# A change to a kernel

A Trainium2 kernel in raw Bass for eight cores. Each change is traced through the code before it is run; then its result is given, and at the end why.

## The inputs

From the reference program:

~~~python
D_MODEL = 1024
BATCH = 1
SEQ = 512
DEPTH = 1
MEM_LEN = 256
MIX_W = D_MODEL // 2
N_BRANCH = 4
CONV_W = MIX_W
CONV_K = 31
DN_HEADS = 4
DN_HEAD_DIM = MIX_W // DN_HEADS
DN_CONV_K = 4
DN_CHUNK = 64
GM_W = MIX_W
GM_GROUPS = 4
GM_CHUNK = 128
POOL_W = MIX_W
POOL_WINDOWS = (2, 4, 8, 16)
POOL_GROUPS = len(POOL_WINDOWS)
XA_HEADS = 4
XA_HEAD_DIM = D_MODEL // XA_HEADS
FFN_W = 4 * D_MODEL
IN_W = 2 * CONV_W + 4 * MIX_W + 2 * DN_HEADS + 2 * GM_W + POOL_W + N_BRANCH * D_MODEL
kernel_name = 'hybrid_gated_conv_deltanet_gmlp_pool_trunk'
_drawn_inputs = setup_inputs
def setup_inputs(seed: int = 0) -> dict:
    key = jax.random.key(seed)
    ks = jax.random.split(key, 40)
    f32 = jnp.float32
    L, D = DEPTH, D_MODEL
    nrm = lambda i, shape, scale: jax.random.normal(ks[i], shape, f32) * scale
    gain = lambda i, shape: 1.0 + 0.1 * jax.random.normal(ks[i], shape, f32)
    dt = jnp.exp(jax.random.uniform(ks[10], (L, DN_HEADS), f32) * (np.log(0.1) - np.log(0.001))
                 + np.log(0.001))
    return {
        'x': nrm(0, (BATCH, SEQ, D), 1.0),
        'mem': nrm(1, (BATCH, MEM_LEN, D), 1.0),
        'norm_mix': gain(2, (L, D)),
        'w_in': nrm(3, (L, D, IN_W), D ** -0.5),
        'conv_a_w': nrm(4, (L, CONV_K, CONV_W), CONV_K ** -0.5),
        'conv_a_b': nrm(5, (L, CONV_W), 0.02),
        'ln_a_g': gain(6, (L, CONV_W)),
        'ln_a_b': nrm(7, (L, CONV_W), 0.02),
        'dn_conv_w': nrm(8, (L, DN_CONV_K, 3 * MIX_W), DN_CONV_K ** -0.5),
        'dn_a_log': jnp.log(jax.random.uniform(ks[9], (L, DN_HEADS), f32, 1.0, 16.0)),
        'dn_dt_bias': dt + jnp.log(-jnp.expm1(-dt)),
        'dn_norm_g': gain(11, (L, DN_HEAD_DIM)),
        'gm_ln_g': gain(12, (L, GM_W)),
        'gm_ln_b': nrm(13, (L, GM_W), 0.02),
        'gm_ws': nrm(14, (L, GM_GROUPS, GM_CHUNK, GM_CHUNK), GM_CHUNK ** -0.5),
        'gm_bs': gain(15, (L, GM_GROUPS, GM_CHUNK)),
        'pool_w': nrm(16, (L, POOL_GROUPS, POOL_W // POOL_GROUPS, POOL_W // POOL_GROUPS),
                      (POOL_W // POOL_GROUPS) ** -0.5),
        'pool_scale': gain(17, (L, POOL_W)),
        'w_branch': nrm(18, (L, N_BRANCH, MIX_W, D), MIX_W ** -0.5),
        'w_out': nrm(19, (L, D, D), D ** -0.5),
        'norm_xa': gain(20, (L, D)),
        'norm_mem': gain(21, (L, D)),
        'xa_wq': nrm(22, (L, D, D), D ** -0.5),
        'xa_wkv': nrm(23, (L, D, 2 * D), D ** -0.5),
        'xa_wo': nrm(24, (L, D, D), D ** -0.5),
        'norm_mlp': gain(25, (L, D)),
        'mlp_w1': nrm(26, (L, D, FFN_W), D ** -0.5),
        'mlp_w2': nrm(27, (L, FFN_W, D), FFN_W ** -0.5),
        'norm_f': gain(28, (D,)),
    }
def setup_inputs(seed=0):
    import zlib
    import numpy as np
    out = dict(_drawn_inputs(seed))
    spreads = {}
    factors = {'conv_a_b': 4.802,
     'ln_a_b': 8.0,
     'gm_ln_g': 2.718,
     'gm_ln_b': 8.0,
     'norm_xa': 6.385,
     'norm_mem': 4.121}
    for name, (base, spread) in spreads.items():
        noise = np.random.default_rng([zlib.crc32(name.encode()), seed]).standard_normal(out[name].shape)
        drawn = base * np.exp(spread * noise) if base else spread * noise
        out[name] = __import__('jax').numpy.asarray(drawn.astype(out[name].dtype))
    for name, factor in factors.items():
        out[name] = (out[name] * factor).astype(out[name].dtype)
    return out
~~~

## The kernel

This version passes the check below. Parts that the changes do not touch are left out, as marked.

~~~python
from contextlib import ExitStack
import numpy as np
import concourse.bass as bass
from concourse import mybir
NCORES = 8
P = 128
D = 1024
SEQ = 512
T = 512
OWN = SEQ // NCORES
MEM = 256
KT = D // P
NC = T // P
MIX = D // 2
# ... lines 15 to 17 left out
FFN = 4 * D
HIST = 32
HALF = 512
# ... lines 21 to 26 left out
RING = 11
SLABS = [("kv", 8), ("conv", 8), ("pool_vg", 8), ("q", 4), ("u_dgate", 8), ("gate_p", 8), ("gate_c", 8),
         ("gate_a", 8), ("proj_p", 4), ("proj_c", 4), ("gate_o", 8), ("proj_a", 4), ("proj_o", 4),
         ("out", 8), ("xq", 8), ("xk", 8), ("xv", 8), ("xo", 8), ("w1", 32), ("w2", 32)]
FIRST = {}
_at = 0
for _name, _n in SLABS:
    FIRST[_name] = _at
    _at += _n
NU = _at // 2
def end(name, slabs=None):
    return (FIRST[name] + (dict(SLABS)[name] if slabs is None else slabs)) // 2
LENT = [(RING - 1 + end("kv"), RING - 1 + end("kv")),
        (RING + end("kv"), end("gate_o") - 1),
        (RING + 1 + end("pool_vg"), end("xk", 4) - 1),
        (RING + 2 + end("gate_c", 4), None),
        (RING + 3 + end("gate_c", 6), None),
        (RING + 3 + end("proj_c", 2), None),
        (RING + 4 + end("gate_o", 2), None), (RING + 5 + end("gate_o", 2), None),
        (RING + 5 + end("proj_a"), None), (RING + 6 + end("proj_a"), None),
        (RING + 7 + end("proj_a"), None)]
PLACES = RING + len(LENT)
PLACE = []
_order, _filled, _last = list(range(RING)), [0] * PLACES, [None] * PLACES
for _u in range(NU):
    _new = [RING + n for n, (first, _) in enumerate(LENT) if first == _u]
    if _new:
        _order = _new + _order
    while _order[0] >= RING and LENT[_order[0] - RING][1] is not None and _u > LENT[_order[0] - RING][1]:
        _order.pop(0)
    _p = _order.pop(0)
    _order.append(_p)
    PLACE.append((_p, _filled[_p], _last[_p]))
    _filled[_p], _last[_p] = _filled[_p] + 1, _u
# ... lines 61 to 66 stand in the diff
for _names in ("ms_mm rstd_mm bd_mm bd_t gam_mm", "pool_sum_mm pool_w_mm mix_mm qsum_mm attn_mm",
               "a_t q_t c_t a_back a_norm_t o_t"):
    for _n, _name in enumerate(_names.split()):
        NTH[_name] = _n + 1
PIECES = {name: 2 * n for n, name in enumerate("merged norm_xa xq attn norm_mlp".split())}
GATE_BANK = (0, 1, 0, 0)
PROJ_BANK = (1, 0, 1, 1)
COLS = {}
_at = 0
for _name, _n in [("norm_mix", 8), ("norm_mem", 8), ("norm_xa", 8), ("norm_mlp", 8), ("conv_w", 4 * TAPS), ("conv_b", 4),
                  ("ln_a_g", 4), ("ln_a_b", 4), ("dn_w", 48), ("pool_s", 4), ("eps6", 1), ("eps5", 1),
                  ("gm_bias", 4), ("wbd", 8 * KT)]:
    COLS[_name] = _at
    _at += _n
NCOLS = _at
ROWS = {}
_at = 0
for _name, _n in [("a_log", 4), ("dt_bias", 4), ("gm_g", MIX), ("gm_b", MIX), ("dn_g", P)]:
    ROWS[_name] = _at
    _at += _n
NROWS = _at
CONST = {}
_at = 0
for _name, _n in [("ident", P), ("tri", P), ("mask", P), ("causal", OWN), ("parity", 2),
                  ("pool", 8 * OWN), ("fold", P)]:
    CONST[_name] = _at
    _at += _n
NCONST = _at
def trunk(nc, wall, x_t, x_own, mem_d, cols_d, rows_d, const_d, ws_d, pool_w_d, norm_f_d, out):
    with ExitStack() as ctx:
        def sb(name, shape):
            return ctx.enter_context(nc.sbuf_tensor(name, shape, F32))
        def sem(name):
            return ctx.enter_context(nc.semaphore(name))
        ring = sb("ring", [P, RING, 2 * D])
# ... lines 102 to 109 left out
        resid, norm_f = rows[:, 8:8 + HALF], rows[:, 8 + HALF:8 + D]
        wbd, bd_rows = sb("wbd", [P, KT, 8]), sb("bd_rows", [P, P])
        with ExitStack() as early:
            split = lambda name, shape: early.enter_context(nc.sbuf_tensor(name, shape, F32R))
            x_hi, x_lo = split("x_hi", [P, KT, T]), split("x_lo", [P, KT, T])
            w_hi, w_lo = split("w_hi", [P, SPLITS, D]), split("w_lo", [P, SPLITS, D])
        mem_buf = sb("mem_buf", [P, 2, 2 * D])
        sig = sb("sig", [P, 5, HALF])
        merged = sb("merged", [P, HALF])
        branch_t = sb("branch_t", [P, 4, MT, OWN])
        lhs = sb("lhs", [P, 2, HALF])
# ... lines 121 to 136 left out
        late_ring = sb("late_ring", [P, 3, 2 * D])
        places = ([ring[:, n, :] for n in range(RING)] + [buf[:, 3, :], mem_buf[:, 1, :], buf[:, 0, :], buf[:, 6, :], buf[:, 4, :]]
                  + [buf[:, n, :] for n in (2, 5, 3)] + [late_ring[:, n, :] for n in range(3)])
        ps = ctx.enter_context(nc.psum_tensor("ps", [P, 8, HALF], F32))
# ... lines 141 to 144 left out
        ident, tri, mask, fold = (const[:, CONST[n]:CONST[n] + P] for n in ("ident", "tri", "mask", "fold"))
# ... lines 146 to 160 left out
        def piece(ap, i):
            return ap[:, i * 2 * P:(i + 1) * 2 * P]
# ... lines 163 to 168 left out
            return [(slice(at, at + n), slice(at + n, at + 2 * n)) for at in range(0, P, 2 * n)]
        k_z, v_feat = feats(0), feats(0)
        k_feat = feats(1)
        k_dec = mats(2)
        y_m = mats(3)
        v_z = feats(5)
        x_c, y_c = (buf[:, 4, n * HALF:(n + 1) * HALF].rearrange("p (h c t) -> p h c t", h=HEADS, c=NC) for n in range(2))
        solved = buf[:, 4, HALF:D].rearrange("p (r k) -> p r k", k=16)
        prod, solved_t = buf[:, 4, D:D + HALF], buf[:, 4, D + HALF:2 * D]
        x_q64 = buf[0:64, 4, D:2 * D].rearrange("p (h c t) -> p h c t", h=HEADS, c=NC)
        v_tok = mats(5)
        a_m = mats(6)
        xin = buf[:, 5:7, :].rearrange("p a (k t) -> p (a k) t", t=T)
        x_sq = buf[:, 2:4, :].rearrange("p a (k t) -> p (a k) t", t=T)
        mem = mem_buf[:, 0, :].rearrange("p (m d) -> p m d", m=2)
        mem_t = mem_buf[:, 1, :].rearrange("p (k m) -> p k m", k=KT)
        qk, qk_t = (buf[:, k, :].rearrange("p (g d) -> p g d", g=2) for k in (0, 1))
        pm, pm_t = qk, qk_t
        probs, probs_t, attn_out, attn_out_t = (sig[:, n, :] for n in range(4))
        x_q, x_q_t = (h_last[:, 4 * n:4 * n + 4, :].rearrange("p k t -> p (k t)") for n in range(2))
        hidden = buf[:, 1, :].rearrange("p (n c) -> p n c", n=4)
        hidden_t = buf[:, 0, :].rearrange("p (n c) -> p n c", n=4)
        junk, mem_junk = rstd, sig[:, 2:4, :].rearrange("p n t -> p (n t)")
        a_gate, silu_gate, u_gelu = sig[:, 4, :], merged, merged
        beta, g_col, gam, egl, egam = (small[:, n, :] for n in range(5))
        k_r, k_std, b_r, b_r2, kbe, kd = (small[:, n, :] for n in range(5, 11))
        s_exp, s_abs = small[:, 11, :], small[:, 12, :]
        q_std, o_sum, o_std, stat = (small[:, n, :] for n in range(13, 17))
        tok_rstd = small[:, 16, 8:8 + NC]
# ... lines 198 to 204 stand in the diff
        names = ("piece_t branch_tr branch_mm small_mm w_hi w_lo x_hi x_lo wbd_ready res_ready res_sq res_sum "
                 "res_root r_ready h_lhs pair_act pair_dve pair_tr pair_t_act pair_t_dve ln_var ln_root "
                 "cols_in const_in rows_in late_in mem_in out_sent x_squared sq_sum ms_root ms_ready h_gain ones_ready h_ready kv_taken "
                 "k_conv v_conv k_silu k_sq v_silu bd_rows g_step bd_act rows_mm dec_pre "
                 "dec_ready dec_exp pool_made k_root k_t k_dec gram_mm a_ready a_diag solved x0 v_t v_tok lv_t "
                 "lv_masked lv_p lv_y x_q64_t x_q64 a2_sig a_tok a_feat a_norm a_branch kv_even z_copied "
                 "p_ready vg_gelu vn_ready c_ready c_feat q_conv q_silu q_sq qsum q_root attn_ready "
                 "u_gelu dg_silu sig_ready proj_taken ks_mm rhs_ready u_mm u_ready s_mm s_ready o_mm o_sq "
                 "o_root q_dec o_ready o_feat memsq mem_root mem_ready mem_tt mem_t merged_ready lhs_ready "
                 "xq_ready xq_feat score_mm neg_max exp_done probs_ready probs_tr probs_t pm_mm ao_mm ao_ready "
                 "ao_feat_act ao_feat_dve relu sq_ready hid_tr hid_feat y_out y_out_act").split()
        s = {n: sem(n) for n in names}
        block = ctx.enter_context(nc.Block())
        @block.sync
# ... lines 219 to 225 stand in the diff
            lent_free = [(s["sq_sum"], 1), (unit_done, end("kv")), (s["v_t"], HEADS), (s["lv_t"], 2 * HEADS),
                         (s["lv_p"], 2 * HEADS), (s["s_mm"], 2 * (NC - 1)),
                         (s["u_mm"], 2 * NC), (s["u_mm"], 2 * NC)] + [(s["branch_tr"], NTH["o_t"])] * 3
            for u in range(1, NU):
                place, _, before = PLACE[u]
                if before is not None:
# ... lines 232 to 241 stand in the diff
            sp.wait_ge(s["y_out"], 1)
            sp.dma_start(piece(out, 0), piece(merged, 0)).then_inc(s["out_sent"], 16)
            sp.wait_ge(s["out_sent"], 32)
        @block.tensor
        def _(pe):
            t = nc.tensor
            def tile_of(name, k):
                n = FIRST[name] + k
                return places[PLACE[n // 2][0]][:, n % 2 * D:n % 2 * D + D]
# ... lines 251 to 259 stand in the diff
                if (FIRST[name] + k) % 2:
                    ins.then_inc(unit_done, 1)
            def transposes(bank, src, n, width=P, at=0, part=slice(0, P)):
                for j in range(n):
                    last = t.transpose(ps[0:P, bank, at + j * width:at + (j + 1) * width], src[part, j * P:(j + 1) * P],
                                       ident[part, part])
                return last
            def halves(bank, left, w, first, last):
                for e in range(2):
                    ins = t.matmul(ps[e * 64:e * 64 + 64, bank, :], left, w[:, e * HALF:(e + 1) * HALF], start=first,
                                   stop=last)
                return ins
            def product(name, bank, left, count=KT, skip=0, kts=None, pieces=None):
                for k in range(count) if kts is None else kts:
                    if pieces and k in (0, 2):
                        pe.wait_ge(pieces[0], pieces[1] + k // 2 + 1)
                    w = slab(name, skip + k)
                    ins = halves(bank, left(k), w, k == 0, k == count - 1)
                    used(name, skip + k, ins)
            own = lambda k: h_last[:, k, OWN:P]
            def gate(b, name, kts):
                if kts[0] == 0:
                    if b == 0:
                        pe.wait_ge(s["z_copied"], 4)
                    elif b == 1:
                        pe.wait_ge(s["u_gelu"], 1)
                        pe.wait_ge(s["dg_silu"], 1)
                    elif b == 2:
                        pe.wait_ge(s["sig_ready"], 1)
# ... lines 289 to 300 left out
            def low(n):
# ... lines 302 to 305 left out
                ins.then_inc(unit_done if n % 2 else s["kv_even"], 1)
# ... lines 307 to 329 left out
            for c in range(NC):
                ins = t.matmul(ps[:, 6, c * P:(c + 1) * P], tok_rstd[:, c:c + 1].to_broadcast([P, P]), ident, start=True,
# ... lines 332 to 335 left out
            for k in range(KT):
                for c in range(NC):
                    ins = t.matmul(ps[32 * c:32 * c + 8, 4, 0:P], wbd[:, k, :], xin[:, k, c * P:(c + 1) * P],
# ... lines 339 to 343 left out
            t.transpose(ps[:, 5, 0:P], bd_rows[:, :], ident).then_inc(s["small_mm"], 1)
# ... lines 345 to 369 left out
            def conv(batch):
                for k in batch:
                    own_rows(slab("conv", k), k, 0, both=2)
# ... lines 373 to 389 left out
            def pool_vg(batch):
                for k in batch:
                    own_rows(slab("pool_vg", k)[:, 0:HALF], k, 2)
                for k in batch:
                    t.matmul(ps[:, 3, :], h_last[:, k, :], tile_of("pool_vg", k)[:, HALF:D], start=k == 0, stop=k == KT - 1)
                if batch[0] == 0:
                    pe.wait_ge(s["a_tok"], 1)
                for k in batch:
                    used("pool_vg", k, hist_rows(tile_of("pool_vg", k)[:, 0:HALF], k, 1))
            def with_history(bank, src):
                for j in range(2):
                    t.transpose(own_part(ps[:, bank, :], j), src[:, j * P:(j + 1) * P], ident)
                return t.transpose(hist_part(ps[:, bank, :]), src[:, 2 * P:3 * P], ident)
# ... lines 403 to 413 left out
            def q_own():
                pe.wait_ge(s["a_feat"], 1)
                for k in range(4):
                    w = slab("q", k)
                    for e in range(2):
                        own_rows(w[:, e * HALF:(e + 1) * HALF], 2 * k + e, 0)
            def q_history():
                pe.wait_ge(s["z_copied"], 2)
                for k in range(4):
                    for e in range(2):
                        ins = hist_rows(tile_of("q", k)[:, e * HALF:(e + 1) * HALF], 2 * k + e, 1)
# ... lines 425 to 466 left out
            def a_tokens():
                pe.wait_ge(pool_step, 2 * TAPS)
                pe.wait_ge(s["c_feat"], 1)
                for f in range(4):
                    ins = t.transpose(ps[0:64, 3, f * P:(f + 1) * P], a_conv[:, f, :], ident)
# ... lines 472 to 478 left out
            def level_products(lv, n):
                for h in range(HEADS):
# ... lines 481 to 483 left out
                    for c in range(NC):
                        for first, second in halves_of(n):
                            right = y_m[second, h, c, second] if lv else y_c[second, h, c, :]
                            ins = t.matmul(ps[first, 4 + h, c * n:(c + 1) * n], a_m[second, h, c, first], right, start=True, stop=True)
                    ins.then_inc(s["lv_t"], 1)
            def level_corrections(lv, n):
                for h in range(HEADS):
                    pe.wait_ge(s["lv_masked"], lv * 4 + h + 1)
                    for c in range(NC):
                        for first, _ in halves_of(n):
                            left_side = x_q64[first, h, c, :] if lv else x_c[first, h, c, :]
                            ins = t.matmul(ps[first, 4 + h, 256 + c * n:256 + (c + 1) * n], left_side, level_t[first, h, c, 0:n],
                                           start=True, stop=True)
                    ins.then_inc(s["lv_p"], 1)
            def quarters_back():
                pe.wait_ge(s["x_q64"], 4)
                for h in range(HEADS):
                    pe.wait_ge(s["lv_y"], h + 1)
                    for c in range(NC):
                        ins = t.transpose(ps[0:64, 4 + h, c * 64:(c + 1) * 64], y_m[0:64, h, c, 0:64], ident[0:64, 0:64])
# ... lines 504 to 541 left out
            def new_values(c):
                for h in range(HEADS):
                    if c == 0:
                        pe.wait_ge(s["lv_y"], 4 + (h + 1 if h < 2 else HEADS))
                    elif h % 2 == 0:
# ... lines 547 to 594 left out
            def mem_features(mt):
                pe.wait_ge(s["mem_ready"], mt + 1)
                for k in range(KT):
                    ins = t.transpose(ps[:, 4 + 2 * mt + k // 4, k % 4 * P:(k % 4 + 1) * P], mem[:, mt, k * P:(k + 1) * P],
                                      ident)
# ... lines 600 to 603 left out
            def features(src, made, before):
                for i in range(2):
                    pe.wait_ge(made, before + i + 1)
                    transposes(PIECE_BANK[i], piece(src, i), 2).then_inc(s["piece_t"], 1)
# ... lines 608 to 611 left out
            features(resid, s["res_ready"], 0)
            product("xq", 0, left(1), kts=range(4), pieces=(s["h_lhs"], 0))
            pe.wait_ge(s["res_sq"], 1)
            t.matmul(ps[:, 3, 0:1], fold, norm[:, 0:1], start=True, stop=True).then_inc(s["res_sum"], 1)
# ... lines 616 to 619 left out
            for g in range(2):
                for d in range(2):
                    w = (slab("xk", g * 4 + d * 2), slab("xk", g * 4 + d * 2 + 1))
                    for f in range(2):
                        for e in range(2):
                            at = (2 * e + d) * P + g * OWN
                            ins = t.matmul(ps[e * 64:e * 64 + 64, 4 + 2 * g + f, :], x_q_t[:, at:at + OWN],
                                           w[e][:, f * HALF:(f + 1) * HALF], start=d == 0, stop=d == 1)
                    used("xk", g * 4 + d * 2 + 1, ins)
            def pair_features(g, bank, src, before):
                pe.wait_ge(s["pair_act"], before + g + 1)
                transposes(bank, src[:, g, 0:HALF], 4).then_inc(s["pair_tr"], 1)
                pe.wait_ge(s["pair_dve"], before + g + 1)
                transposes(bank + 1, src[:, g, HALF:D], 4).then_inc(s["pair_tr"], 1)
# ... lines 634 to 648 left out
            for g in range(2):
                pe.wait_ge(s["probs_t"], g + 1)
                for f in range(2):
                    for mt in range(2):
                        ins = t.matmul(ps[:, 2 * g + f, :], probs_t[:, g * MEM + mt * P:g * MEM + (mt + 1) * P],
                                       mem[:, mt, f * HALF:(f + 1) * HALF], start=mt == 0, stop=mt == 1)
# ... lines 655 to 659 left out
            for quarter, pieces in enumerate((s["pair_t_act"], s["pair_t_dve"])):
                for g in range(2):
                    pe.wait_ge(pieces, 3 + g)
                    for k in range(4 * quarter, 4 * quarter + 4):
                        w = slab("xv", k)
# ... lines 665 to 667 left out
                                           pm_t[:, g, k * P + e * OWN:k * P + (e + 1) * OWN],
                                           w[:, h * 256:(h + 1) * 256], start=k == 0, stop=k == KT - 1)
                        if g:
                            used("xv", k, ins)
                        elif k == KT - 1:
                            ins.then_inc(s["ao_mm"], 1)
            features(attn_out, s["ao_ready"], 0)
            def attn_left(k):
                h, j = k // 2, k % 2
                at = (h // 2 * 2 + j) * P + h % 2 * OWN
                return attn_out_t[:, at:at + OWN]
            for i in range(2):
                pe.wait_ge((s["ao_feat_act"], s["ao_feat_dve"])[i], 1)
                product("xo", 3, attn_left, kts=range(4 * i, 4 * i + 4))
            features(resid, s["res_ready"], 2)
            def hidden_features(n):
                pe.wait_ge(s["sq_ready"], n + 1)
                transposes(n % 2, hidden[:, n, :], 4).then_inc(s["hid_tr"], 1)
            for n in range(4):
                product("w1", 4 + n, left(0), skip=KT * n, pieces=None if n else (s["h_lhs"], 2))
                if n == 0:
                    pe.wait_ge(s["res_sq"], 2)
                    t.matmul(ps[:, 3, 0:1], fold, norm[:, 4:5], start=True, stop=True).then_inc(s["res_sum"], 1)
                elif n > 2:
                    pe.wait_ge(s["hid_feat"], n - 2)
                    hidden_features(n - 1)
                else:
                    hidden_features(n - 1)
            pe.wait_ge(s["r_ready"], 2)
# ... lines 697 to 714 stand in the diff
            flat = solved.rearrange("p r k -> p (r k)")
            g.memset(flat, 0.0).then_inc(s["pool_made"], 1)
            pool.wait_ge(s["const_in"], 16)
            pool.wait_ge(s["pool_made"], POOL_MADE["x_zero"])
            for j in range(2):
                g.tensor_copy(flat[:, 16 * j:16 * j + 33 * 15 + 1:33], parity[:, j:j + 1].to_broadcast([P, 16])).then_inc(s["pool_made"], 1)
            pool.wait_ge(unit_done, RING + end("kv"))
            g.memset(buf[:, 3, :], 0.0).then_inc(s["pool_made"], 1)
            pool.wait_ge(s["late_in"], 16 * 3)
            ws4 = ws[:, :].rearrange("p (g t) -> p g t", g=4)
            g.tensor_tensor(ws4, ws4, tri[:, OWN:P].unsqueeze(1).to_broadcast([P, 4, OWN]), ALU.mult).then_inc(s["pool_made"], 1)
            taps_w = cols[:, COLS["conv_w"]:COLS["conv_w"] + 4 * TAPS].rearrange("p (f k) -> p f k", f=4)
            bias = cols[:, COLS["conv_b"]:COLS["conv_b"] + MT].unsqueeze(2).to_broadcast([P, MT, OWN])
            acc = a_conv[:, :, :]
            pool.wait_ge(s["a_feat"], 1)
            pool.wait_ge(s["solved"], 1)
            for tap in range(TAPS):
                at = HIST - TAPS + 1 + tap
                w = taps_w[:, :, tap:tap + 1].to_broadcast([P, MT, OWN])
                g.tensor_tensor(tap_tmp[:, :, :], a_feat[:, :, at:at + OWN], w, ALU.mult).then_inc(pool_step, 1)
                pool.wait_ge(pool_step, 2 * tap + 1)
                g.tensor_tensor(acc, tap_tmp[:, :, :], acc if tap else bias, ALU.add).then_inc(pool_step, 1)
                pool.wait_ge(pool_step, 2 * tap + 2)
        @block.scalar
        def _(act):
            a = nc.scalar
            def copy(dst, src, tell, scale=1.0):
                a.activation(dst, src, ACT.Copy, scale=scale).then_inc(s[tell], 1)
            def high(n):
                if n >= SPLITS:
                    m = n - SPLITS
                    act.wait_ge(*((unit_done, (m + 1) // 2) if m % 2 else (s["kv_even"], m // 2 + 1)))
# ... lines 747 to 753 stand in the diff
            act.wait_ge(s["cols_in"], 16)
            x_high(0)
            x_high(1)
            high(0)
            high(1)
            for k in range(2, KT):
                x_high(k)
            act.dma_start(rows[:, 0:8], rows_d[0:8].partition_broadcast(P)).then_inc(s["rows_in"], 16)
            for n in range(2):
                a.activation(x_sq[:, 4 * n:4 * n + 4, :], xin[:, 4 * n:4 * n + 4, :], ACT.Square).then_inc(s["x_squared"], 1)
            high(2)
            act.dma_start(rows[:, 8:NROWS], rows_d[8:NROWS].partition_broadcast(P)).then_inc(s["late_in"], 16)
            high(3)
            high(4)
            act.wait_ge(s["small_mm"], NTH["ms_mm"])
            a.activation(tok_rstd, ps[:, 7, 0:NC], ACT.Sqrt, bias=col("eps6"), scale=1.0 / D).then_inc(s["ms_root"], 1)
            high(5)
            for k in range(KT):
                copy(h_last[:, k, :], xin[:, k, T - P:T], "h_gain", col("norm_mix", k))
            high(6)
            high(7)
            def silu_k(h):
                act.wait_ge(s["k_conv"], h + 1)
                a.activation(k_feat[:, h, :], k_feat[:, h, :], ACT.Silu).then_inc(s["k_silu"], 1)
            def silu_v(h):
                act.wait_ge(s["v_conv"], h + 1)
                a.activation(v_feat[:, h, :], v_feat[:, h, :], ACT.Silu).then_inc(s["v_silu"], 1)
            silu_k(0)
            silu_k(1)
            act.wait_ge(s["rows_in"], 16)
# ... lines 784 to 799 left out
            act.wait_ge(unit_done, end("kv"))
# ... lines 801 to 804 left out
            for h in range(HEADS):
                act.wait_ge(s["k_t"], h + 1)
                for c in range(NC):
                    n = h * NC + c
                    a.activation(k_junk(h)[:, c, :], ps[:, 4 + h, c * P:(c + 1) * P], ACT.Square,
                                 accum_out=k_std[:, n:n + 1]).then_inc(s["k_sq"], 1)
            act.wait_ge(s["k_sq"], HEADS * NC)
            a.activation(k_std, k_std, ACT.Sqrt, bias=col("eps6")).then_inc(s["k_root"], 1)
            act.wait_ge(unit_done, end("conv"))
# ... lines 814 to 827 left out
            for mt in range(2):
                if mt:
                    act.wait_ge(s["memsq"], mt)
                a.activation(mem_junk, mem[:, mt, :], ACT.Square, accum_out=norm[:, 12 + mt:13 + mt]).then_inc(s["memsq"], 1)
            act.wait_ge(unit_done, end("pool_vg"))
# ... lines 833 to 841 left out
            act.wait_ge(unit_done, end("q"))
# ... lines 843 to 846 left out
            act.wait_ge(unit_done, end("u_dgate"))
            a.activation(u_gelu[0:64, :], ps[0:64, 1, :], ACT.Gelu).then_inc(s["u_gelu"], 1)
            a.activation(silu_gate[64:128, :], ps[64:128, 1, :], ACT.Silu).then_inc(s["dg_silu"], 1)
            def gate_sigmoid(b):
                act.wait_ge(unit_done, end(("gate_p", "gate_c", "gate_a", "gate_o")[b]))
# ... lines 852 to 856 left out
            a.activation(norm[:, 14:16], norm[:, 12:14], ACT.Sqrt, bias=col("eps6"), scale=1.0 / D).then_inc(s["mem_root"], 1)
# ... lines 858 to 871 left out
            a.activation(q_sq[:, :, :], q_feat[:, :, :], ACT.Square).then_inc(s["q_sq"], 1)
            act.wait_ge(s["vn_ready"], 1)
            for dst, src in ((resid, x_own), (norm_f, norm_f_d)):
                act.dma_start(dst, src).then_inc(s["rows_in"], 16)
# ... lines 876 to 884 left out
            for h in range(HEADS):
                a.activation(junk[64:128, h * P:(h + 1) * P], o_head(h), ACT.Square,
                             accum_out=o_sum[64:128, h:h + 1]).then_inc(s["o_sq"], 1)
# ... lines 888 to 904 left out
            for i in range(2):
                act.wait_ge(s["piece_t"], PIECES["merged"] + i + 1)
                copy(piece(lhs[:, 0, :], i), ps[:, PIECE_BANK[i], 0:2 * P], "lhs_ready")
            mem_copy(1)
            def residual_root(n, bank, at):
                act.wait_ge(s["res_ready"], 2 * n)
                a.activation(junk[:, 0:HALF], resid[:, :], ACT.Square, accum_out=norm[:, at:at + 1]).then_inc(s["res_sq"], 1)
                act.wait_ge(s["res_sum"], n)
                a.activation(norm[:, at + 1:at + 2], ps[:, bank, 0:1], ACT.Sqrt, bias=col("eps6"),
                             scale=1.0 / D).then_inc(s["res_root"], 1)
            residual_root(1, 3, 0)
            act.wait_ge(s["r_ready"], 1)
            act.wait_ge(unit_done, end("xq"))
            for i in range(2):
                copy(piece(x_q, i), piece(ps[:, 0, :], i), "xq_ready", norm[:, 2:3])
            for i in range(2):
                act.wait_ge(s["piece_t"], PIECES["xq"] + i + 1)
                copy(piece(x_q_t, i), ps[:, PIECE_BANK[i], 0:2 * P], "xq_feat")
            def pair_copy(g, dst, bank, made, n, tell):
                act.wait_ge(made, n)
                copy(dst[:, g, 0:HALF], ps[:, bank, :], tell)
            pair_copy(0, qk, 4, unit_done, end("xk", 4), "pair_act")
            pair_copy(1, qk, 6, unit_done, end("xk"), "pair_act")
            pair_copy(0, qk_t, 0, s["pair_tr"], 1, "pair_t_act")
            pair_copy(1, qk_t, 2, s["pair_tr"], 3, "pair_t_act")
            for g in range(2):
                act.wait_ge(s["neg_max"], g + 1)
                a.activation(probs[:, g * MEM:(g + 1) * MEM], ps[:, 4 + g, 0:MEM], ACT.Exp, bias=soft[:, g:g + 1],
                             scale=1.0 / 16.0, accum_out=soft[:, 2 + g:3 + g]).then_inc(s["exp_done"], 1)
                act.wait_ge(s["probs_tr"], g + 1)
                copy(probs_t[:, g * MEM:(g + 1) * MEM], ps[:, 6 + g, 0:MEM], "probs_t")
            for g in range(2):
                pair_copy(g, pm, 2 * g, s["pm_mm"], g + 1, "pair_act")
            for g in range(2):
                act.wait_ge(s["pair_tr"], 2 * g + 5)
                for k in range(MT):
                    ins = a.activation(pm_t[:, g, k * P:(k + 1) * P], ps[:, 4 + 2 * g, k * P:(k + 1) * P], ACT.Copy,
                                       scale=col("norm_mem", k))
                ins.then_inc(s["pair_t_act"], 1)
            for g in range(2):
                act.wait_ge(*((unit_done, end("xv")) if g else (s["ao_mm"], 1)))
                copy(piece(attn_out, g), ps[:, g, 0:2 * P], "ao_ready")
            act.wait_ge(s["piece_t"], PIECES["attn"] + 1)
            copy(piece(attn_out_t, 0), ps[:, PIECE_BANK[0], 0:2 * P], "ao_feat_act")
            residual_root(2, 3, 4)
            act.wait_ge(s["r_ready"], 2)
            def hidden_copy(n):
                act.wait_ge(s["hid_tr"], n + 1)
                copy(hidden_t[:, n, :], ps[:, n % 2, :], "hid_feat")
            for n in range(4):
                act.wait_ge(unit_done, end("w1", KT * (n + 1)))
                a.activation(hidden[:, n, :], ps[:, 4 + n, :], ACT.Relu, scale=norm[:, 6:7]).then_inc(s["relu"], 1)
# ... lines 957 to 969 stand in the diff
        @block.vector
        def _(dve):
            v = nc.vector
            steps = [0]
            def done(ins):
                steps[0] += 1
                ins.then_inc(dve_step, 1)
                dve.wait_ge(dve_step, steps[0])
            bcol = lambda ap, h: ap[:, 4 * h:4 * h + 4].unsqueeze(2).to_broadcast([P, NC, P])
            chunks = lambda ap: ap.rearrange("p (c t) -> p c t", c=NC)
            v.memset(ones[:, :], 1.0).then_inc(s["ones_ready"], 1)
            done(v.memset(bd_rows[:, :], 0.0))
            def x_low(k):
                dve.wait_ge(s["x_hi"], k + 1)
                v.scalar_tensor_tensor(out=x_lo[:, k, :], in0=xin[:, k, :], scalar=col("norm_mix", k),
                                       in1=x_hi[:, k, :].bitcast(F32), op0=ALU.mult, op1=ALU.subtract).then_inc(s["x_lo"], 1)
            def low(n):
                dve.wait_ge(s["w_hi"], n + 1)
                v.tensor_tensor(w_lo[:, n % SPLITS, :], ring[:, n // 2, n % 2 * D:n % 2 * D + D],
                                w_hi[:, n % SPLITS, :].bitcast(F32), ALU.subtract).then_inc(s["w_lo"], 1)
            dve.wait_ge(s["cols_in"], 16)
            x_low(0)
            x_low(1)
            low(0)
            low(1)
            for k in range(2, KT):
                x_low(k)
            gain = cols[:, COLS["norm_mix"]:COLS["norm_mix"] + KT].unsqueeze(2)
# ... lines 998 to 1010 left out
            def take(n, dst):
                dve.wait_ge(*((unit_done, (n + 1) // 2) if n % 2 else (s["kv_even"], n // 2 + 1)))
# ... lines 1013 to 1040 left out
            dve.wait_ge(s["rows_in"], 16)
# ... lines 1042 to 1121 left out
            v.transpose(buf[:, 4, HALF:D], buf[:, 4, 0:HALF]).then_inc(s["x0"], 1)
# ... lines 1123 to 1133 left out
            def level_masks(lv, n):
                for h in range(HEADS):
                    dve.wait_ge(s["lv_t"], lv * 4 + h + 1)
                    for first, _ in halves_of(n):
                        ins = v.tensor_copy(level_t[first, h, :, 0:n], ps[first, 4 + h, 0:NC * n].rearrange("p (c t) -> p c t", c=NC))
                    ins.then_inc(s["lv_masked"], 1)
            def level_done(lv, n):
                for h in range(HEADS):
                    dve.wait_ge(s["lv_p"], lv * 4 + h + 1)
                    for first, second in halves_of(n):
                        half = y_m[first, h, :, second]
                        ins = v.tensor_tensor(half, half, ps[first, 4 + h, 256:256 + NC * n].rearrange("p (c t) -> p c t", c=NC),
# ... lines 1146 to 1177 left out
            def mem_normed():
                dve.wait_ge(s["mem_root"], 1)
                done(v.reciprocal(norm[:, 14:16], norm[:, 14:16]))
                for mt in range(2):
                    v.tensor_scalar(mem[:, mt, :], mem[:, mt, :], norm[:, 14 + mt:15 + mt], None, ALU.mult).then_inc(s["mem_ready"], 1)
# ... lines 1183 to 1201 left out
            def branch(i):
                dve.wait_ge(s["sig_ready"], i + 1)
                dve.wait_ge(unit_done, end(("proj_p", "proj_c", "proj_a", "proj_o")[i]))
                if i == 3:
                    for n in range(2):
                        done(v.tensor_tensor(piece(sig[:, i, :], n), piece(sig[:, i, :], n), piece(ps[:, PROJ_BANK[i], :], n), ALU.mult))
                        v.tensor_tensor(piece(merged, n), piece(sig[:, 0, :], n), piece(sig[:, i, :], n),
# ... lines 1209 to 1220 left out
            for c in range(NC):
# ... lines 1222 to 1254 left out
                elif c == 1:
                    with_queries()
                elif c == 2:
# ... lines 1258 to 1275 left out
            def residual(name):
                dve.wait_ge(unit_done, end(name))
                for i in range(2):
                    v.tensor_tensor(piece(resid, i), piece(resid, i), piece(ps[:, 3, :], i), ALU.add).then_inc(s["res_ready"], 1)
            def normed_left(n, gain):
                g = cols[:, COLS[gain]:COLS[gain] + KT].rearrange("p (e j) -> p j e", e=2).unsqueeze(3).to_broadcast([P, 4, 2, OWN])
                for i in range(2):
                    dve.wait_ge(s["piece_t"], PIECES[gain] + i + 1)
                    v.tensor_tensor(piece(lhs[:, n, :], i).rearrange("p (j e t) -> p j e t", j=2, e=2),
                                    ps[:, PIECE_BANK[i], 0:2 * P].rearrange("p (j e t) -> p j e t", j=2, e=2),
                                    g[:, 2 * i:2 * i + 2], ALU.mult).then_inc(s["h_lhs"], 1)
            def scale(count, at):
                dve.wait_ge(s["res_root"], count)
                v.reciprocal(norm[:, at + 1:at + 2], norm[:, at:at + 1]).then_inc(s["r_ready"], 1)
            dve.wait_ge(s["rows_in"], 16 * 3)
            residual("out")
            normed_left(1, "norm_xa")
            scale(1, 1)
            def pair_copy(g, dst, bank, made, n, tell):
                dve.wait_ge(made, n)
                v.tensor_copy(dst[:, g, HALF:D], ps[:, bank + 1, :]).then_inc(s[tell], 1)
            pair_copy(0, qk, 4, unit_done, end("xk", 4), "pair_dve")
            pair_copy(1, qk, 6, unit_done, end("xk"), "pair_dve")
            pair_copy(0, qk_t, 0, s["pair_tr"], 2, "pair_t_dve")
            pair_copy(1, qk_t, 2, s["pair_tr"], 4, "pair_t_dve")
            for g in range(2):
                dve.wait_ge(s["score_mm"], g + 1)
                done(v.reduce_max(soft[:, g:g + 1], ps[:, 4 + g, 0:MEM], X))
                v.tensor_scalar(soft[:, g:g + 1], soft[:, g:g + 1], -1.0 / 16.0, None, ALU.mult).then_inc(s["neg_max"], 1)
                dve.wait_ge(s["exp_done"], g + 1)
                done(v.reciprocal(soft[:, 2 + g:3 + g], soft[:, 2 + g:3 + g]))
                at = slice(g * MEM, (g + 1) * MEM)
                v.tensor_scalar(probs[:, at], probs[:, at], soft[:, 2 + g:3 + g], None, ALU.mult).then_inc(s["probs_ready"], 1)
            for g in range(2):
                pair_copy(g, pm, 2 * g, s["pm_mm"], g + 1, "pair_dve")
            for g in range(2):
                dve.wait_ge(s["pair_tr"], 2 * g + 6)
                v.tensor_tensor(pm_t[:, g, HALF:D].rearrange("p (k t) -> p k t", t=P),
                                ps[:, 5 + 2 * g, :].rearrange("p (k t) -> p k t", t=P),
                                cols[:, COLS["norm_mem"] + MT:COLS["norm_mem"] + KT].unsqueeze(2).to_broadcast([P, MT, P]),
                                ALU.mult).then_inc(s["pair_t_dve"], 1)
            dve.wait_ge(s["piece_t"], PIECES["attn"] + 2)
            v.tensor_copy(piece(attn_out_t, 1), ps[:, PIECE_BANK[1], 0:2 * P]).then_inc(s["ao_feat_dve"], 1)
            dve.wait_ge(s["res_sq"], 1)
            residual("xo")
            normed_left(0, "norm_mlp")
            scale(2, 5)
# ... lines 1323 to 1333 stand in the diff
def _blocks(w, first, n):
    k = w.shape[0] // P
    return w[:, first:first + n * P].reshape(k, P, n, P).transpose(2, 1, 0, 3).reshape(n, P, k * P)
def _stream(w_in, w_branch, w_out, wq, wkv, wo, w1, w2):
    rows_of = lambda w: w.reshape(-1, P, w.shape[1])
    dn = 2 * MIX
    gm = dn + 4 * MIX + 2 * HEADS
    gate = gm + 3 * MIX
    piece = lambda at, n=MIX: rows_of(w_in[:, at:at + n])
    pairs = lambda a, b: np.concatenate([a, b], 2)
    q = piece(dn)
    wk_t = np.ascontiguousarray(wkv[:, 0:D].T).reshape(2, 2, 2, P, D).transpose(0, 2, 1, 3, 4).reshape(8, P, D)
    parts = [
        _blocks(w_in, dn + MIX, 8), piece(0, D).reshape(KT, P, 2, 2, MIX // 2).swapaxes(2, 3).reshape(KT, P, D), pairs(piece(gm + 2 * MIX), piece(gm + MIX)),
        pairs(q[0::2], q[1::2]), pairs(piece(gm), piece(dn + 3 * MIX)),
        piece(gate + 3 * D, D), piece(gate + 2 * D, D), piece(gate, D),
        rows_of(w_branch[3]), rows_of(w_branch[2]), piece(gate + D, D),
        rows_of(w_branch[0]), rows_of(w_branch[1]), rows_of(w_out), rows_of(wq), wk_t, rows_of(wkv[:, D:]), rows_of(wo),
    ]
    parts += [rows_of(w1[:, n * D:(n + 1) * D]) for n in range(FFN // D)]
    parts.append(rows_of(w2))
    return np.concatenate(parts, 0).reshape(NU, 2, P, D).transpose(0, 2, 1, 3).reshape(NU, P, 2 * D)
def _cols(a):
    return a.reshape(-1, P).T
def _constants(core):
    i = np.arange(P)
    r, c = i[:, None], i[None, :]
    parts = [r == c, r <= c, FAR * (r <= c), -FAR * (r > c)[:, OWN:], i[:, None] // 16 % 2 == np.arange(2)]
    dst = OWN * core + np.arange(OWN)[None, :]
# ... lines 1363 to 1365 left out
    own, before = OWN * core + np.arange(OWN)[:, None], OWN * core - HIST + np.arange(HIST)[:, None]
# ... lines 1367 to 1371 left out
def kernel(x, mem, norm_mix, w_in, conv_a_w, conv_a_b, ln_a_g, ln_a_b, dn_conv_w, dn_a_log, dn_dt_bias,
           dn_norm_g, gm_ln_g, gm_ln_b, gm_ws, gm_bs, pool_w, pool_scale, w_branch, w_out, norm_xa, norm_mem,
           xa_wq, xa_wkv, xa_wo, norm_mlp, mlp_w1, mlp_w2, norm_f):
# ... lines 1375 to 1379 left out
    halves = lambda a: a.reshape(-1, 2, HALF).transpose(1, 0, 2).reshape(-1, HALF)
    bd = 2 * MIX + 4 * MIX
    wall = _stream(w_in, ar(w_branch)[0], ar(w_out)[0], ar(xa_wq)[0], ar(xa_wkv)[0], ar(xa_wo)[0], ar(mlp_w1)[0],
                   ar(mlp_w2)[0])
    shared = {
        "wall": wall,
        "mem_d": ar(mem)[0].reshape(2, P, D).transpose(1, 0, 2),
# ... lines 1387 to 1389 left out
        "norm_f_d": halves(np.repeat(ar(norm_f)[None], OWN, 0)),
    }
    gm_ws, gm_bs = ar(gm_ws)[0], ar(gm_bs)[0]
    padded = np.concatenate([np.zeros((SEQ - OWN, D), f32), x], 0)
    in_maps = []
    for core in range(NCORES):
# ... lines 1396 to 1400 left out
        own = {
            "x_t": window.T.reshape(KT, P, T).transpose(1, 0, 2),
            "x_own": halves(window[T - OWN:]),
# ... lines 1404 to 1416 left out
    args["out"] = nc.dram_tensor("out", (P, HALF), F32, kind="ExternalOutput").ap()
    trunk(nc, **args)
    r = run(nc, in_maps, core_ids=list(range(NCORES)))
    return np.concatenate([o["out"].reshape(2, OWN, HALF).transpose(1, 0, 2).reshape(OWN, D) for o in r.results], 0)[None]
~~~

## The check

Each version is built for the chip and then run in the instruction-level simulator with its race detector on. The run must end, and the outputs must be finite and agree with the reference within bounds. A version can fail by a data race, a semaphore race, a deadlock, NaN or inf, wrong values, a read of memory that it has not written, or a refusal by the build. The simulator fills memory that was never written with NaN and refuses most reads of bytes that still belong to an earlier tile.

## Change 1, to the kernel above

~~~diff
--- before.py
+++ after.py
@@ -61,6 +61,7 @@
 X_PARTS = [(0, 2), (2, 4), (4, 6), (6, 8)]
 X_PART = [n for n, (first, end_) in enumerate(X_PARTS) for _ in range(first, end_)]
 SPLITS = 3
+LATE = 3
 POOL_MADE = {name: n + 1 for n, name in enumerate("x_zero x_even x_odd y_zero ws".split())}
 G_STEP = {name: n + 1 for n, name in enumerate("softplus_in log_decay cumulated".split())}
 NTH = {}
@@ -198,7 +199,7 @@
         moments, soft, norm = small[:, 17, :], small[:, 18, :], small[:, 19, :]
         raw_in = [sem(f"raw_in{n}") for n in range(PLACES)]
         part_in = sem("part_in")
-        x_in = [sem(f"x_in{n}") for n in range(len(X_PARTS))]
+        slice_in = [sem(f"slice_in{n}") for n in range(len(X_PARTS))]
         unit_done = sem("unit_done")
         dve_step = sem("dve_step")
         pool_step = sem("pool_step")
@@ -219,7 +220,7 @@
         def _(sp):
             sp.dma_start(cols[:, :], cols_d).then_inc(s["cols_in"], 16)
             for n, (first, after) in enumerate(X_PARTS):
-                sp.dma_start(xin[:, first:after, :], x_t[:, first:after, :]).then_inc(x_in[n], 16)
+                sp.dma_start(xin[:, first:after, :], x_t[:, first:after, :]).then_inc(slice_in[n], 16)
                 if n == 0:
                     sp.dma_start(ring[:, 0, 0:D], wall[0][:, 0:D]).then_inc(part_in, 16)
                     sp.dma_start(ring[:, 0, D:2 * D], wall[0][:, D:2 * D]).then_inc(raw_in[0], 16)
@@ -232,10 +233,10 @@
                     sp.wait_ge(unit_done, before + 1)
                 elif place >= RING:
                     sp.wait_ge(*lent_free[place - RING])
-                if u < NU - 1:
+                if u < NU - LATE:
                     sp.dma_start(places[place], wall[u]).then_inc(raw_in[place], 16)
                 else:
-                    sp.dma_start(places[place][:, 0:D], wall[u][:, 0:D]).then_inc(part_in, 16)
+                    sp.dma_start(places[place][:, 0:D], wall[u][:, 0:D]).then_inc(slice_in[u - (NU - LATE)], 16)
                     sp.dma_start(places[place][:, D:2 * D], wall[u][:, D:2 * D]).then_inc(raw_in[place], 16)
                 if u == 1:
                     sp.dma_start(const[:, :], const_d).then_inc(s["const_in"], 16)
@@ -251,9 +252,10 @@
             def slab(name, k):
                 n = FIRST[name] + k
                 place, before, _ = PLACE[n // 2]
-                if n == 2 * NU - 2:
-                    pe.wait_ge(part_in, 32)
-                elif n % 2 == 0 or n == 2 * NU - 1:
+                late = n // 2 - (NU - LATE)
+                if late >= 0 and n % 2 == 0:
+                    pe.wait_ge(slice_in[late], 32)
+                elif late >= 0 or n % 2 == 0:
                     pe.wait_ge(raw_in[place], 16 * (before + 1))
                 return tile_of(name, k)
             def used(name, k, ins):
@@ -697,18 +699,18 @@
             def hidden_left(k):
                 n, j, e = k // 8, k % 4, k % 8 // 4
                 return hidden_t[:, n, j * P + e * OWN:j * P + (e + 1) * OWN]
+            for e in range(2):
+                t.matmul(ps[e * 64:e * 64 + 64, 3, :], ident[:, e * 64:e * 64 + 64], resid, start=True, stop=False)
             for k in range(FFN // P):
                 if k % 8 == 0:
                     if k == 8:
                         pe.wait_ge(s["hid_feat"], 2)
                         hidden_features(3)
                     pe.wait_ge(s["hid_feat"], k // 8 + 1)
-                ins = halves(3, hidden_left(k), slab("w2", k), k == 0, k == FFN // P - 1)
+                ins = halves(3, hidden_left(k), slab("w2", k), False, k == FFN // P - 1)
                 used("w2", k, ins)
-            for i in range(2):
-                pe.wait_ge(s["res_sq"], 3 + i)
-                ins = t.matmul(ps[:, 2, 0:1], fold, norm[:, (8, 11)[i]:(9, 12)[i]], start=i == 0, stop=i == 1)
-            ins.then_inc(s["res_sum"], 1)
+            pe.wait_ge(s["res_sq"], 3)
+            t.matmul(ps[:, 2, 0:1], fold, norm[:, 8:9], start=True, stop=True).then_inc(s["res_sum"], 1)
         @block.gpsimd
         def _(pool):
             g = nc.gpsimd
@@ -747,7 +749,7 @@
                 act.wait_ge(*((raw_in[n // 2], 16) if n else (part_in, 16)))
                 copy(w_hi[:, n % SPLITS, :], ring[:, n // 2, n % 2 * D:n % 2 * D + D], "w_hi")
             def x_high(k):
-                act.wait_ge(x_in[X_PART[k]], 16)
+                act.wait_ge(slice_in[X_PART[k]], 16)
                 copy(x_hi[:, k, :], xin[:, k, :], "x_hi", col("norm_mix", k))
             act.wait_ge(s["ones_ready"], 1)
             a.activation(soft[:, 15:16], ones[:, 0:1], ACT.Sqrt)
@@ -957,13 +959,12 @@
                 if n:
                     hidden_copy(n - 1)
             hidden_copy(3)
-            for i in range(2):
-                act.wait_ge(s["res_ready"], 5 + i)
-                a.activation(piece(junk, i), piece(resid, i), ACT.Square,
-                             accum_out=norm[:, (8, 11)[i]:(9, 12)[i]]).then_inc(s["res_sq"], 1)
+            act.wait_ge(unit_done, end("w2"))
+            a.activation(junk[:, 0:HALF], ps[:, 3, :], ACT.Square, accum_out=norm[:, 8:9]).then_inc(s["res_sq"], 1)
             act.wait_ge(s["res_sum"], 3)
             a.activation(norm[:, 9:10], ps[:, 2, 0:1], ACT.Sqrt, bias=col("eps6"), scale=1.0 / D).then_inc(s["res_root"], 1)
             act.wait_ge(s["r_ready"], 3)
+            act.wait_ge(s["res_ready"], 5)
             copy(piece(merged, 1), piece(lhs[:, 1, :], 1), "y_out_act", norm[:, 10:11])
             act.wait_ge(s["y_out_act"], 1)
             act.dma_start(piece(out, 1), piece(merged, 1)).then_inc(s["out_sent"], 16)
@@ -1323,11 +1324,11 @@
             for n in range(4):
                 dve.wait_ge(s["relu"], n + 1)
                 v.tensor_tensor(hidden[:, n, :], hidden[:, n, :], hidden[:, n, :], ALU.mult).then_inc(s["sq_ready"], 1)
-            dve.wait_ge(s["res_sq"], 2)
-            residual("w2")
-            dve.wait_ge(s["res_ready"], 6)
+            dve.wait_ge(s["rows_in"], 16 * 3)
+            dve.wait_ge(s["res_sq"], 3)
             y_gain = lhs[:, 1, :]
-            done(v.tensor_tensor(y_gain, resid[:, :], norm_f[:, :], ALU.mult))
+            v.tensor_tensor(y_gain, ps[:, 3, :], norm_f[:, :], ALU.mult).then_inc(s["res_ready"], 1)
+            dve.wait_ge(s["res_ready"], 5)
             scale(3, 9)
             dve.wait_ge(s["r_ready"], 3)
             v.tensor_scalar(piece(merged, 0), piece(y_gain, 0), norm[:, 10:11], None, ALU.mult).then_inc(s["y_out"], 1)
~~~

### Trace

1. The hunks in diff order.
- `LATE = 3` is added at module level.
- `x_in` becomes `slice_in`, four semaphores, at the declaration and at the x loads on SP.
- The SP weight loop splits the last three units, not one. First halves tell `slice_in[u - (NU - LATE)]` instead of `part_in`.
- `slab` computes `late` and waits on `slice_in[late]` at 32 for even slabs, or on `raw_in[place]` for late odd ones.
- On PE, two identity matmuls put `resid` in PSUM bank 3, `halves` gets `False` for first, and one fold matmul into bank 2 replaces two.
- On ScalarE, `x_high` uses the new name, one Square reads `ps[:, 3, :]`, and a `res_ready` wait at 5 is added.
- On VectorE, `residual("w2")` goes. The gain product reads bank 3 into `lhs[:, 1, :]`, with waits on `rows_in`, `res_sq` 3 and `res_ready` 5.

2. Unit numbers. The `SLABS` counts sum to 188, so `NU` = 94. The `w2` slabs are 156 to 187, units 78 to 93. The late units are 91, 92 and 93, all inside `w2`, with indices 0, 1 and 2. `len(X_PARTS)` is 4, so each index is in range.

3. Are bytes and waits matched in the late units?
- Unit 91: slab 182 is even, `late` = 0, and it waits `slice_in[0]` at 32. The SP half `[:, 0:D]` is what `tile_of` gives for an even n. Slab 183 waits `raw_in[place]` at 16*(before+1), told by the half `D:2 * D`.
- Unit 93: slabs 186 and 187 use `slice_in[2]` and `raw_in`.
- Unit 90: `late` = -1, so slab 180 waits `raw_in` for the whole tile, loaded by one DMA since 90 < 91. Slab 181 follows on the same queue.
Each fill still adds exactly 16 to `raw_in[place]`, so the count in `PLACE` holds.

4. Can `slice_in[0]` be met by mixed increments? Its first 16 come from x part 0. Its second 16 come from unit 91, which SP issues only after the preceding waits on `unit_done` in its loop. Those values need PE to have consumed kv slabs, which need `x_hi` from ScalarE, whose `x_high(0)` passed `act.wait_ge(slice_in[X_PART[k]], 16)`. The same holds for parts 1 and 2 through `x_high(2)` and `x_high(4)`. So the first DMA has fully counted before the second is issued. A wait at 32 needs both in full, and the wait at 16 was passed long before. The Trainium skill's DMA page warns about two DMAs in flight sharing one semaphore; these two are never in flight together.

5. `part_in` is now told once, by the first half of unit 0. The only printed wait on it is `(part_in, 16)` for n = 0. The wait at 32 went with the old `slab` branch, so nothing is left waiting for a second load.

6. Does the seed put the right row in each partition? `ident[:, e*64:e*64+64]` transposed times `resid` gives rows e*64 to e*64+63 of `resid`, stored at `ps[e*64:e*64+64, 3, :]`. `halves` puts output columns `e * HALF` onward on the same partitions. `x_own` is arranged by `halves(...)` with half 0 on the first 64 rows and half 1 on the next, so the layouts agree. Both operands are F32 in SBUF, K is 128, M is 64, N is 512, one bank. That is legal.

7. Are the accumulation bits right? e = 0 with `start=True` clears bank 3 on partitions 0–63 and e = 1 on 64–127, as the PSUM page of the Trainium skill describes zero regions per bank and quadrant. The second does not touch the first. All 64 later w2 matmuls have start false on bits already set, so they add. `hidden_features(3)` at k = 8 writes bank 1, so no other start reaches bank 3. The seed goes through PE, not through an engine write, so the warning about nonzero seeds does not apply. The last pair, k = 31, has stop true.

8. Is `resid` final when PE reads it, and is bank 3 free? `features(resid, s["res_ready"], 2)` on PE waited for 3 and 4, the two increments of `residual("xo")`. The same increments end VectorE's reads of bank 3 for `xo`. ScalarE's Sqrt read `ps[:, 3, 0:1]` in `residual_root(2, 3, 4)`; it tells `res_root` 2, then `scale(2, 5)` tells `r_ready` 2. `pe.wait_ge(s["r_ready"], 2)` stands before the new matmuls. The relus read banks 4 to 7 and the hidden copies banks 0 and 1. Nothing writes `resid` later, since `residual("w2")` is gone.

9. That block also took `dve.wait_ge(s["res_sq"], 2)`, which guarded the overwrite of `resid` against ScalarE's square, and `dve.wait_ge(unit_done, end("w2"))`. The first hazard no longer exists. The second order must come from elsewhere: `act.wait_ge(unit_done, end("w2"))` at 94, then the Square tells `res_sq` 3, and `dve.wait_ge(s["res_sq"], 3)` follows it. The 94th increment sits on the e = 1 matmul of k = 31, and matmuls complete in order on PE, so the full sum is present.

10. Do engines collide in bank 3? ScalarE's Square finishes before `res_sq` reaches 3, and VectorE reads only afterwards. PE's fold matmul, also released at 3, writes bank 2 while VectorE reads bank 3. ScalarE's Sqrt reads bank 2 only after `res_sum` 3. There is no same-bank overlap.

11. Semaphore counts at the tail.
- `res_sq`: 1, 2, then 3 by the new Square. PE and VectorE wait for 3.
- `res_sum`: 1, 2, 3.
- `res_ready`: 2 from `out`, 4 after `xo`, 5 by the gain product. No wait for 6 remains.
- `res_root` and `r_ready` reach 3.
VectorE waits for ScalarE's Square, which needs only PE's 94. PE's fold needs only that Square. ScalarE's Sqrt needs the fold, the reciprocal needs the Sqrt, and the final copy needs the reciprocal. No cycle appears.

12. Scalars and operands of the tail. `norm[:, 8:9]` now holds the whole row's 512 squares; `fold` adds the two halves, and one product replaces the split in 8 and 11. `scale(3, 9)` reads column 9 and writes column 10, used by both output halves. The gain product has one PSUM input and one SBUF input, FP32, writing SBUF. `lhs[:, 1, :]` was last read by PE for `xq`, far behind. `norm_f` is covered by `rows_in` at 48. The output copy on ScalarE has `r_ready` 3 and `res_ready` 5; VectorE waits for 5 itself before its own read. `junk` was last written in `residual_root(2, ...)`, completed before `r_ready` 2.

13. Values: bank 3 holds residual plus feed-forward sum, its squares feed the root, and the product with `norm_f` is scaled by the reciprocal. That is the same formula as before, with a slightly different order of FP32 addition.

14. Weighing. No fault was found. The riskiest new access is PE's seed write into bank 3, ahead of `hid_feat`; `pe.wait_ge(s["r_ready"], 2)` closes it. Next comes VectorE's direct read of bank 3, closed by `dve.wait_ge(s["res_sq"], 3)`. A left-out line still naming `x_in` would be the remaining risk, and none is printed. The forecast is that the version passes.

Verdict before the run: it passes the check (chance of passing: 93 in 100).

### Result

The version passed the check. It also gave the right result on a Trainium2 chip.

## Why change 1 passed

A near version failed with a data race:

~~~text
PsumBankConflict: PSUM bank conflict (core 0): Activation READ(ps) and the earlier DVE READ(ps) both use PSUM bank 3, partitions 0-31, and nothing orders them: the earlier instruction is DVE instruction #342 and engine Activation is only synchronized with DVE instructions through #341.
Prior Instruction I-2774 : DVE TensorTensor wait:S[unit_done]>=94 out=[dt.float32@lhs_set+512:[[1024, 128], [1, 512]]] in=[dt.float32@ps_set+1536:[[4096, 128], [1, 512]], dt.float32@rows_set+520:[[1160, 128], [1, 512]]] op=AluOpType.mult  update:S[res_ready]++1
[cut]
~~~

From that version to this one:

~~~diff
--- before.py
+++ after.py
@@ -1326,5 +1326,5 @@
                 v.tensor_tensor(hidden[:, n, :], hidden[:, n, :], hidden[:, n, :], ALU.mult).then_inc(s["sq_ready"], 1)
             dve.wait_ge(s["rows_in"], 16 * 3)
-            dve.wait_ge(unit_done, end("w2"))
+            dve.wait_ge(s["res_sq"], 3)
             y_gain = lhs[:, 1, :]
             v.tensor_tensor(y_gain, ps[:, 3, :], norm_f[:, :], ALU.mult).then_inc(s["res_ready"], 1)
~~~

The weak spot is the end of `w2`, where ScalarE and VectorE both read PSUM bank 3. ScalarE waits for `unit_done` at `end("w2")`, which is 94, and squares `ps[:, 3, :]`. Its completion takes `res_sq` from 2 to 3. VectorE's `dve.wait_ge(s["res_sq"], 3)` holds `v.tensor_tensor(y_gain, ps[:, 3, :], norm_f[:, :], ALU.mult)` until then, so the two reads never overlap.

In the near version VectorE waited only for `unit_done` 94, the same value that frees ScalarE. The message prints that wait on DVE I-2774 and says Activation is ordered with DVE only through #341, not #342. The Activation instruction's details are cut, but the Square is the only ScalarE read of bank 3 that the printed tail has after `w2`. The PSUM page decides that this is a fault: two engines in one bank and quadrant collide even when both only read.

The sum in the bank is also sound. The two `ident` matmuls with `start=True` clear and set their own 64 partitions each, after `r_ready` 2. The 64 `w2` matmuls pass `False` and add. `slice_in` is reused only after its first 16 was consumed, because SP's later loads follow PE's progress.

The trace in hindsight. The forecast was right. Steps 9 and 10 decided it: they noticed that the removed block took `dve.wait_ge(unit_done, end("w2"))` with it, found the order through ScalarE's Square and `res_sq` 3, and checked the bank. The near run shows that this order is needed. Step 8 rests partly on an order between `scale(2, 5)` and bank 3's reader, which the printed lines give. Step 12 says that `fold` adds the halves and that PE last read `lhs[:, 1, :]` for `xq`; the values of `fold` and the body of `left` are in left-out lines. The pass settles step 14's doubt about an unseen line still naming `x_in`.

To carry over. When a second engine starts reading a PSUM bank directly, in a quadrant that another engine also reads, check that the two reads are ordered, as here by one reader's completion semaphore gating the other; a shared wait on the producer leaves the two reads free to collide.
